# A change to a kernel

A Trainium2 kernel in raw Bass. Each change is traced through the code before it is run; then its result is given, and at the end why.

## The inputs

From the reference program:

~~~python
D_MODEL = 1024
BATCH = 1
SEQ = 256
DEPTH = 1
D_MIX = D_MODEL
D_CONV = D_MIX // 2
CONV_GROUPS = 8
D_GLA = D_MIX - D_CONV
GLA_HEADS = 4
HEAD_V = D_GLA // GLA_HEADS
HEAD_K = HEAD_V // 2
D_GLA_K = GLA_HEADS * HEAD_K
GATE_RANK = 16
GATE_NORMALIZER = 16.0
CHUNK = 64
D_FF = 2816
CONV_WIDTH = 3
EPS = 1e-6
SPLIT_SIZES = (D_CONV, D_CONV, D_CONV,
               D_GLA_K, D_GLA_K, D_GLA, D_GLA,
               GATE_RANK, GATE_RANK)
D_IN = sum(SPLIT_SIZES)
QBLK = 128
P_DIM = 256
MLA_HEADS = 8
Q_LORA = 256
KV_LORA = 128
NOPE_D = 64
ROPE_D = 32
V_D = 64
ROPE_THETA = 10000.0
ML_HEADS = 4
ML_HD = 128
ML_W = ML_HEADS * ML_HD
CONV_K = 4
MIX_W = MLA_HEADS * V_D + ML_W
IN_W = Q_LORA + KV_LORA + ROPE_D + ML_W + ML_W + ML_HEADS + ML_HEADS
N_GROUPS = 4
EXPERTS_PER_GROUP = 8
N_EXPERTS = N_GROUPS * EXPERTS_PER_GROUP
TOP_K = 2
D_EXPERT = 256
MOE_BLK = 128
_drawn_inputs = setup_inputs
def setup_inputs(seed=0):
    out = dict(first_inputs(seed))
    for name, value in second_inputs(seed + 1).items():
        if name != "x":
            out[name + "_2"] = value
    return out
def setup_inputs(seed=0):
    import zlib
    import numpy as np
    out = dict(_drawn_inputs(seed))
    spreads = {}
    factors = {'gate_bias_fwd': 2.871,
     'gate_bias_bwd': 2.804,
     'q_norm_g_2': 8.0,
     'kv_norm_g_2': 7.984,
     'conv_b_2': 3.882,
     'b_igate_2': 64.0,
     'mh_norm_g_2': 13.791,
     'ml_skip_2': 24.863,
     'b_router_group_2': 64.0,
     'b_router_expert_2': 42.057,
     'norm_ple_g_2': 64.0,
     'norm_ffn_g_2': 6.189}
    for name, (base, spread) in spreads.items():
        noise = np.random.default_rng([zlib.crc32(name.encode()), seed]).standard_normal(out[name].shape)
        drawn = base * np.exp(spread * noise) if base else spread * noise
        out[name] = jnp.asarray(drawn.astype(out[name].dtype))
    for name, factor in factors.items():
        out[name] = (out[name] * factor).astype(out[name].dtype)
    return out
~~~

## The kernel

This version passes the check below. Parts that the changes do not touch are left out, as marked.

~~~python
from contextlib import ExitStack
import numpy as np
import concourse.bass as bass
from concourse import mybir
F32 = mybir.dt.float32
F32R = mybir.dt.float32r
BF16 = mybir.dt.bfloat16
I32 = mybir.dt.int32
ALU = mybir.AluOpType
ACT = mybir.ActivationFunctionType
AX = mybir.AxisListType.X
P = 128
SEQ = 256
TB = SEQ // P
D = 1024
KD = D // P
# ... lines 17 to 47 left out
ROWS = (("norm_mix_pre", 8), ("norm_ffn_pre", 8), ("conv_a", 12), ("gate_bias_fwd", 2), ("gate_bias_bwd", 2),
        ("gla_head_norm", 1), ("norm_mix_g_2", 8), ("q_norm_g_2", 2), ("kv_norm_g_2", 1), ("conv_w_2", 16),
        ("conv_b_2", 4), ("mh_norm_g_2", 4), ("ml_skip_2", 4), ("norm_ffn_g_2", 8), ("norm_ple_g_2", 8))
def build(nc, a, out):
    with ExitStack() as ctx:
        sems = {}
        STEPS = {
            "pe_mix1": (("lr_done", 1), ("q_done", 1), ("pre_done", 2), ("k_done", 1), ("v_done", 2), ("gc_done", 2),
                        ("scores_done", 4), ("kot_done", 2), ("gv_done", 2), ("kv_done", 3), ("gb_done", 2),
                        ("o_done", 2), ("go_done", 2), ("onT_done", 2)),
# ... lines 58 to 79 stand in the diff
            base = 0
            for step, count in steps:
                shared[step] = (group, base)
                base += count
        def at(name, n):
            return n + shared[name][1] if name in shared else n
        def sig(name):
            name = shared[name][0] if name in shared else name
            if name not in sems:
                sems[name] = ctx.enter_context(nc.semaphore(name))
            return sems[name]
        def sb(name, shape, dt=F32):
            return ctx.enter_context(nc.sbuf_tensor(name, shape, dt))
        ps = ctx.enter_context(nc.psum_tensor("ps", [P, 8, 512], F32))
        x_tok = sb("x_tok", [P, TB, D])
# ... lines 95 to 97 left out
        hT = hh[:, TB * D:2 * TB * D].rearrange("p (k t) -> p k t", k=KD)
# ... lines 99 to 103 left out
        ident = sb("ident", [P, P])
        ones = sb("ones", [P, P])
# ... lines 106 to 110 left out
        stat = sb("stat", [P, 64])
# ... lines 112 to 115 left out
        arena = sb("arena", [P, NAR])
# ... lines 117 to 126 left out
        off = [0]
        def take(n):
            o = off[0]
            off[0] += n
            assert off[0] <= NAR, off
            return arena[:, o:o + n]
        def v3(t, a_):
            return t.rearrange("p (a b) -> p a b", a=a_)
# ... lines 135 to 151 left out
        off[0] += -off[0] % 8
        Q_IN = off[0]
# ... lines 154 to 161 left out
        wlr = v3(take(48 * KD), KD)
# ... lines 163 to 168 left out
        h1 = [v3(rounded("h1_high", junk_at, 0, 2 * D), KD), v3(rounded("h1_low", hh_at, 0, 2 * D), KD)]
        y1 = [v3(rounded("y1_high", arena_at, Q_IN, 2 * D), KD), v3(rounded("y1_low", hh_at, 2 * D, 2 * D), KD)]
        off[0] = 0
        iot = take(SEQ)
        ustrict = take(P)
        wr = v3(take(288), KD)
        brt = take(36)
# ... lines 176 to 179 left out
        off[0] += -off[0] % 8
        cwp = [take(12) for _ in range(2)]
        bns = v3(take(48), 8)
# ... lines 183 to 190 stand in the diff
        FRONT = NAR - 4 * UNIT
        assert off[0] <= FRONT
        off[0] = FRONT
        uact = [v3(take(512), 2) for _ in range(2)]
        gact = [v3(take(512), 2) for _ in range(2)]
        cgt = [v3(take(512), 2) for _ in range(2)]
        cvt = [v3(take(512), 2) for _ in range(2)]
        KEEP = off[0]
        assert (arena_at // 4 + KEEP) % 8 == 0
        w_up_hl = [v4(t, 4, KD) for t in split_pair("w_up", arena_at, KEEP, 4096)]
        uact_hl = [v4(t, 2, 2) for t in split_pair("uact", arena_at, KEEP + 8192, 1024)]
        hT_hl = [v3(t, KD) for t in split_pair("hT", W_at, 0, 2048)]
# ... lines 203 to 205 left out
        off[0] = KEEP
        csq = take(256)
        nmax, nmaxh, rsum = (v3(take(16), TB) for _ in range(3))
        off[0] += 208
# ... lines 210 to 220 left out
        assert off[0] <= KEEP + UNIT
        off[0] = KEEP + UNIT
# ... lines 223 to 226 left out
        assert off[0] <= KEEP + 2 * UNIT
        off[0] = KEEP + 2 * UNIT
# ... lines 229 to 232 left out
        assert off[0] <= NAR
        off[0] = FRONT
# ... lines 235 to 237 left out
        assert off[0] <= KEEP
# ... lines 239 to 249 left out
        ucol = stat[:, 52:60]
# ... lines 251 to 254 left out
        off[0] = ROUTE
        RK = v3(take(64), 2)
        WK = v3(take(64), 2)
        rint = take(16).bitcast(I32)
# ... lines 259 to 265 stand in the diff
        rgt = take(56)
        pT = v3(take(512), 2)
        assert off[0] <= PTOK
# ... lines 269 to 272 left out
        assert 768 <= ROUTE and TEMP + 512 <= off[0] - 512
        sg = arena[:, PTOK:PTOK + 256]
        aT = v3(arena[:, PTOK + 256:PTOK + 512], 2)
        SC = mask2[:].rearrange("p a t -> p (a t)")
        xg = v3(junk[:], KD)
        Yp = v3(gbc[:], 2)
# ... lines 279 to 336 left out
        def _(sp):
            for b in range(TB):
                sp.dma_start(x_tok[:, b, :], a["x"][0, b * P:(b + 1) * P, :]).then_inc(sig("x_landed"), 16)
# ... lines 340 to 368 left out
            sp.wait_ge(sig("x_ready"), 2)
            for dst, src in ((wr[:, :, 0:N_GRP], a["w_router_group_2"][0].rearrange("(k p) n -> p k n", p=P)),
                             (wr[:, :, N_GRP:36], a["w_router_expert_2"][0].rearrange("(k p) n -> p k n", p=P)),
                             (brt[:, 0:N_GRP], a["b_router_group_2"][0:1, :].broadcast_to([P, N_GRP])),
                             (brt[:, N_GRP:36], a["b_router_expert_2"][0:1, :].broadcast_to([P, N_EXP])),
# ... lines 374 to 376 left out
                             (ptok, a["p_2"][0, 0].rearrange("(b p) c -> p b c", p=P))):
# ... lines 378 to 393 left out
            def load_chunk(n):
                g, j = divmod(chunk_of(n), CPG)
                sp.dma_start(ring(n), w_moe[g, j]).then_inc(sig(f"ring{n % RING}_landed"), 16)
# ... lines 397 to 403 stand in the diff
            for n in range(RING, NITEM):
                g, j = divmod(n - RING, CPG)
                if j == 0:
# ... lines 407 to 427 left out
        def _(pool):
            pool.memset(ident[:], 0.0).then_inc(sig("cleared"), 1)
            pool.memset(ones[:], 1.0).then_inc(sig("cleared"), 1)
# ... lines 431 to 437 left out
            pool.affine_select(out=ident[:], in_=ident[:], compare_op=ALU.not_equal, fill=1.0, base=0,
# ... lines 439 to 449 left out
            pool.wait_ge(sig("x_ready"), 2)
            n = 0
            for t, v in ((sel4, 0.0), (cmask, 0.0), (ustrict, 1.0), (onesr[0:4], 1.0), (quarter[:, 0, :], 0.0), (quarter[:, 1, :], 0.25)):
# ... lines 453 to 463 left out
            pool.affine_select(out=sel4[0:4], in_=sel4[0:4], compare_op=ALU.not_equal, fill=-1.0, base=0,
                               pattern=[[-1, 4], [0, P]], channel_multiplier=1).then_inc(sig("const2"), 1)
            pool.wait_ge(sig("const2"), 1)
            pool.affine_select(out=cmask[:, 0:P], in_=cmask[:, 0:P], compare_op=ALU.is_ge, fill=NEG, base=0,
                               pattern=[[1, P]], channel_multiplier=-1).then_inc(sig("const2"), 1)
            pool.wait_ge(sig("const2"), 2)
# ... lines 470 to 475 stand in the diff
            pool.memset(vext[:, :, :, 128:129], 1.0).then_inc(sig("edges_ready"), 1)
            pool.memset(v2[:, :, :, VD:VD + 1], 1.0).then_inc(sig("edges_ready"), 1)
            pool.wait_ge(sig("edges_ready"), 3)
# ... lines 479 to 489 left out
                pool.wait_ge(sig("sel_built"), 6 + n)
            pool.tensor_copy(selr, selw).then_inc(sig("sel_built"), 1)
            pool.wait_ge(sig("sel_built"), 8)
# ... lines 493 to 498 stand in the diff
                count[0] += 1
                ins.then_inc(sig("act_chain"), 1)
                act.wait_ge(sig("act_chain"), count[0])
            act.dma_start(prow[0:NROW, :], a["rows"]).then_inc(sig("rows_landed"), 16)
            act.dma_start(frow3, a["conv_ffn"][0].rearrange("t (r c) -> r t c", c=P)).then_inc(sig("frow_landed"), 16)
            def norm(r, halves=range(TB)):
                for b in halves:
                    if r == 0:
                        act.wait_ge(sig("x_landed"), 32)
                    else:
                        act.wait_ge(sig("x_ready"), 2 * (r - 1) + b + 1)
                    link(act.activation(junk[:], x_tok[:, b, :], ACT.Square, scale=D ** -0.5,
                                        accum_out=stat[:, 4 * r + b:4 * r + b + 1]))
                    if r == 0 and b == 0:
                        act.wait_ge(sig("cleared"), 8)
                    act.activation(stat[:, 4 * r + 2 + b:4 * r + 3 + b], stat[:, 4 * r + b:4 * r + b + 1], ACT.Sqrt,
                                   bias=epsc[:]).then_inc(sig("std_ready"), 1)
            def hand_over(r, b):
                n = 2 * r + b
                for h in range(2):
# ... lines 519 to 522 left out
                    act.activation(junk[:, 512 * h:512 * h + 512], ps[:, 4 + 2 * b + h, :], ACT.Square, scale=D ** -0.5,
                                   accum_out=stat[:, 60 + h:61 + h]).then_inc(sig("ysq_ready"), 1)
                act.wait_ge(sig("yms_ready"), n + 1)
                act.activation(stat[:, 42 + 4 * r + b:43 + 4 * r + b], stat[:, 40 + 4 * r + b:41 + 4 * r + b], ACT.Sqrt)\
# ... lines 527 to 530 left out
                for h in range(2):
                    act.wait_ge(sig("xh_ready"), 2 * n + h + 1)
                    act.activation(junk[:, 512 * h:512 * h + 512], x_tok[:, b, 512 * h:512 * h + 512], ACT.Square, scale=D ** -0.5,
                                   accum_out=stat[:, 62 + h:63 + h]).then_inc(sig("xhsq_ready"), 1)
                act.wait_ge(sig("xms_ready"), n + 1)
                act.activation(stat[:, c + 2:c + 3], stat[:, c:c + 1], ACT.Sqrt).then_inc(sig("std_ready"), 1)
                act.wait_ge(sig("rstd_ready"), n + 1)
                act.mul(hn[:, b, 512:D], x_tok[:, b, 512:D], stat[:, c + 2:c + 3]).then_inc(sig("hn_half"), 1)
            def round_h(j):
                b, h = divmod(j, 2)
                act.wait_ge(sig("hT_ready"), 4 + j + 1)
                o = (slice(None), slice(4 * h, 4 * h + 4), slice(b * P, b * P + P))
                act.copy(hT_hl[0][o], hT[o]).then_inc(sig("hT_high"), 1)
# ... lines 544 to 546 left out
            for j in range(4):
                b, h = divmod(j, 2)
                act.wait_ge(sig("hT_ready"), j + 1)
                o = (slice(None), slice(4 * h, 4 * h + 4), slice(b * P, b * P + P))
                act.copy(h1[0][o], hT[o]).then_inc(sig("h1_high"), 1)
            def round_panel(n, chunks=range(4)):
# ... lines 553 to 555 left out
                for c in chunks:
                    act.copy(piece(panel_hl(n)[0], n, c), piece(panel(n), n, c)).then_inc(sig("dense_high"), 1)
            round_panel(0)
            act.wait_ge(sig("lr_done"), at("lr_done", 1))
            act.copy(lr[0:48], ps[0:48, 2, 0:SEQ]).then_inc(sig("lr_ready"), 1)
# ... lines 561 to 568 left out
            act.copy(kT, ps[:, 6, :]).then_inc(sig("k_ready"), 1)
            round_panel(2)
            for b in range(TB):
                act.wait_ge(sig("v_done"), at("v_done", b + 1))
                act.copy(v_tok[:, b, :], ps[:, (7, 2)[b], :]).then_inc(sig("v_ready"), 1)
# ... lines 574 to 580 left out
            for h in range(2):
                act.wait_ge(sig("gc_done"), at("gc_done", h + 1))
                act.copy(gcT[:, 2 * h:2 * h + 2, :], ps[:, 3 + h, :]).then_inc(sig("gc_ready"), 1)
            round_panel(4)
            for b in range(TB):
                act.wait_ge(sig("kot_done"), at("kot_done", b + 1))
                act.copy(kot[:, b], ps[:, b, :]).then_inc(sig("kot_ready"), 1)
            round_panel(5)
            for h in range(2):
                act.wait_ge(sig("gb_done"), at("gb_done", h + 1))
                act.copy(gbT[:, 2 * h:2 * h + 2, :], ps[:, 2 + h, :]).then_inc(sig("gb_ready"), 1)
# ... lines 592 to 595 left out
            act.copy(y1[0][:, 0:4, :], yT[:, 0:4, :]).then_inc(sig("y1_high"), 1)
            act.wait_ge(sig("oms_ready"), at("oms_ready", 1))
            act.activation(stat[:, 28:36], stat[:, 20:28], ACT.Sqrt, scale=1.0 / P, bias=epsc[:]).then_inc(sig("ostd_ready"), 1)
# ... lines 599 to 605 left out
            for b in range(TB):
                act.wait_ge(sig("yb_ready"), at("yb_ready", b + 1))
                o = (slice(None), slice(4, 8), slice(b * P, b * P + P))
                act.copy(y1[0][o], yT[o]).then_inc(sig("y1_high"), 1)
# ... lines 610 to 615 left out
            def split_up(p, q, h):
                act.wait_ge(sig(f"up_landed{q}"), h * 32 + 32)
                for c in range(4):
# ... lines 619 to 621 left out
                    act.copy(w_up_hl[0][:, c], U[q][:, :, g, i * P:(i + 1) * P]).then_inc(sig("up_high"), 1)
            def conv_mlp(p, q, h, more=True):
# ... lines 624 to 635 left out
                for i in range(2):
                    if not (isinstance(p, int) and p == 0):
                        act.wait_ge(sig("down_used"), p * 2 + i)
                    act.copy(w_dn_hl[0][:, i], DN[q][:, i]).then_inc(sig("down_high"), 1)
# ... lines 640 to 642 left out
                act.copy(uact_hl[0][:, q], uact[q]).then_inc(sig("uact_high"), 1)
            act.wait_ge(sig("x_ready"), 2)
# ... lines 645 to 654 left out
            for i in range(2):
                act.wait_ge(sig("up_used"), p * 4 + 2 * i + 1)
                act.copy(last_dn[0][i], DN[0][:, i]).then_inc(sig("down_high"), 1)
# ... lines 658 to 664 left out
                act.copy(uact_hl[0][:, 0, i], uact[0][:, i]).then_inc(sig("uact_high"), 1)
# ... lines 666 to 676 left out
            act.activation(stat[:, 48:52], stat[:, 48:52], ACT.Sqrt, bias=epsc[:]).then_inc(sig("cstd_ready"), 1)
# ... lines 678 to 680 left out
            for h in range(2):
                act.wait_ge(sig("xm_done"), at("xm_done", h + 1))
                act.copy(xmT[:, 2 * h:2 * h + 2, 3:259], v3(ps[:, 6 + h, :], 2)).then_inc(sig("xm_ready"), 1)
# ... lines 684 to 692 left out
            for hp in range(4):
                act.wait_ge(sig("ka_done"), at("ka_done", hp + 1))
                act.copy(kTa[0:64, 2 * hp:2 * hp + 2, :], v3(ps[0:64, 4 + hp, :], 2)).then_inc(sig("kn_ready"), 1)
            for b in range(TB):
                act.wait_ge(sig("v2_done"), at("v2_done", b + 1))
                act.copy(v2[:, b, :, 0:VD], v3(ps[:, b, :], A_HEADS)).then_inc(sig("v2_ready"), 1)
            for h in range(2):
                act.wait_ge(sig("mq_done"), at("mq_done", h + 1))
                act.copy(mqT[:, 2 * h:2 * h + 2, :], v3(ps[:, 2 + h, :], 2)).then_inc(sig("mq_ready"), 1)
# ... lines 702 to 709 left out
            for b in range(TB):
                act.wait_ge(sig("mv_done"), at("mv_done", b + 1))
                act.copy(vext[:, b, :, 0:128], v3(ps[:, 4 + b, :], 4)).then_inc(sig("mv_ready"), 1)
            act.wait_ge(sig("nt_done"), at("nt_done", 1))
            act.wait_ge(sig("sel_built"), 5)
            for r in (0, 64):
                act.copy(nm[r:r + A_HEADS], ps[r:r + A_HEADS, 7, 0:256]).then_inc(sig("nm_high"), 1)
            for h in range(M_HEADS):
                act.activation(xcT[:, h, :], xcT[:, h, :], ACT.Copy, scale=par_c("ml_skip_2", h)).then_inc(sig("skip_ready"), 1)
            for n, (kb, h, heads) in enumerate(ST):
                act.wait_ge(sig("st_done"), n + 1)
                act.activation((EA, EB)[kb][:, h:h + heads, :], v3(ps[:, n % 2, :], heads), ACT.Exp).then_inc(sig("e_ready"), 1)
            act.activation(small[:, 8:9], epsc[:], ACT.Sqrt).then_inc(sig("table_ready"), 1)
            for b in range(TB):
                act.wait_ge(sig("oT_done"), at("oT_done", b + 1))
# ... lines 725 to 730 stand in the diff
            act.wait_ge(sig("msub_ready"), at("msub_ready", 1))
            act.activation(sm[4], sm[4], ACT.Exp).then_inc(sig("rt_exp"), 1)
            act.wait_ge(sig("rounds_ready"), 1)
            for name in ("sc_ready", "sg_ready", "ypa_ready", "ypb_ready", "aT_ready"):
                act.sem_inc(sig(name), 1)
            def act_step(n):
# ... lines 737 to 739 left out
                act.copy(SC, ps[:, 0, 0:256]).then_inc(sig("sc_ready"), 1)
                act.wait_ge(sig("at_done"), n + 2)
                act.copy(aT, v3(ps[:, 3, 0:256], 2)).then_inc(sig("aT_ready"), 1)
                act.wait_ge(sig("downw_used"), n * DNC + 2 * DNC)
                act.copy(Yp[:, 1, :], ps[:, 2, :]).then_inc(sig("ypb_ready"), 1)
                act.copy(Yp[:, 0, :], ps[:, 3, :]).then_inc(sig("ypa_ready"), 1)
# ... lines 746 to 755 left out
            for b in range(TB):
                act.wait_ge(sig("rple_ready"), b + 1)
                for half in range(2):
                    act.wait_ge(sig("pg_done"), 2 * b + half + 1)
                    act.activation(sgate[:, b, 512 * half:512 * half + 512], ps[:, 4 + 2 * b + half, :],
                                   ACT.Sigmoid, scale=stat[:, 18 + b:19 + b]).then_inc(sig("sgate_ready"), 1)
# ... lines 762 to 771 left out
        def _(dve):
            def link(ins, count=[0]):
                count[0] += 1
                ins.then_inc(sig("dve_chain"), 1)
                dve.wait_ge(sig("dve_chain"), count[0])
# ... lines 777 to 782 left out
            def norm(r, gain):
# ... lines 784 to 789 left out
                for j in range(4):
                    b, h = divmod(j, 2)
                    dve.wait_ge(sig("hT_done"), 4 * r + j + 1)
                    dve.tensor_tensor(hT[:, 4 * h:4 * h + 4, b * P:(b + 1) * P],
                                      ps[:, h, :].rearrange("p (k t) -> p k t", k=4),
                                      par_c(gain, 4 * h, 4).unsqueeze(2).broadcast_to([P, 4, P]),
                                      ALU.mult).then_inc(sig("hT_ready"), 1)
            def turn_out(r, gain, j):
# ... lines 798 to 800 left out
                dve.tensor_tensor(hT[:, 4 * h:4 * h + 4, b * P:(b + 1) * P], v3(ps[:, bank, :], 4),
                                  par_c(gain, 4 * h, 4).unsqueeze(2).broadcast_to([P, 4, P]), ALU.mult).then_inc(sig("hT_ready"), 1)
            def hand_over(r, gain):
                dve.wait_ge(sig("gbc_landed"), 16 * (r + 1))
                for b in range(TB):
# ... lines 806 to 822 left out
                    for h in range(2):
                        o = (slice(None), b, slice(512 * h, 512 * h + 512))
                        dve.scalar_tensor_tensor(x_tok[o], hn[o], ry, x_tok[o], ALU.mult, ALU.add).then_inc(sig("xh_ready"), 1)
                    dve.wait_ge(sig("xh_ready"), 2 * n + 2)
                    dve.sem_inc(sig("x_ready"), 1)
# ... lines 828 to 834 left out
                    dve.reciprocal(stat[:, c + 2:c + 3], stat[:, c + 2:c + 3]).then_inc(sig("rstd_ready"), 1)
# ... lines 836 to 840 left out
            def lower_h(j):
# ... lines 842 to 844 left out
                dve.tensor_tensor(hT_hl[1][o], hT[o], hT_hl[0][o].bitcast(F32), ALU.subtract).then_inc(sig("hT_low"), 1)
            norm(0, "norm_mix_pre")
            for j in range(4):
# ... lines 848 to 850 left out
                dve.tensor_tensor(h1[1][o], hT[o], h1[0][o].bitcast(F32), ALU.subtract).then_inc(sig("h1_low"), 1)
# ... lines 852 to 877 left out
            dve.sem_inc(sig("rest_ready"), 1)
# ... lines 879 to 903 left out
            for k in range(3):
# ... lines 905 to 916 left out
                dve.sem_inc(sig("S_ready"), 1)
# ... lines 918 to 935 left out
            dve.tensor_reduce(stat[:, 20:28], v3(osq.rearrange("p a t -> p (a t)"), 8), AX, ALU.add).then_inc(sig("oms_ready"), 1)
# ... lines 937 to 995 left out
            dve.sem_inc(sig("tap_done"), 1)
            dve.sem_inc(sig("uact_ready"), 1)
# ... lines 998 to 1029 left out
            dve.wait_ge(sig("const2"), 3)
# ... lines 1031 to 1045 left out
            dve.sem_inc(sig("ang_ready"), 1)
# ... lines 1047 to 1116 left out
            dve.sem_inc(sig("warg_all"), 1)
# ... lines 1118 to 1175 left out
            dve.sem_inc(sig("mvar_ready"), 1)
            dve.wait_ge(sig("mstd_ready"), 1)
            link(dve.reciprocal(mstd, mstd))
            for b in range(TB):
                for h in range(M_HEADS):
                    v = hmt[:, b, h * P:(h + 1) * P]
                    dve.tensor_scalar(v, v, mmv[:, 2 * h + b, 0:1], mstd[:, 2 * h + b:2 * h + b + 1],
                                      ALU.subtract, ALU.mult).then_inc(sig("hmn_ready"), 1)
            dve.wait_ge(sig("skip_ready"), at("skip_ready", 4))
            for b in range(TB):
                dve.wait_ge(sig("hmT_done"), at("hmT_done", b + 1))
                y = hT[:, 4:8, b * P:(b + 1) * P]
                link(dve.tensor_tensor(y, v3(ps[:, 2 + b, :], 4),
# ... lines 1189 to 1217 stand in the diff
            def wide(t, n):
                return t.unsqueeze(2).broadcast_to([P, 2, n])
            def first_max(vals, top, hot, io, n):
                link(dve.tensor_reduce(top, vals, AX, ALU.max))
                link(dve.tensor_tensor(hot, vals, wide(top, n), ALU.is_equal))
# ... lines 1223 to 1230 stand in the diff
            em = e32[0]
            link(dve.tensor_tensor(em.rearrange("p b (g e) -> p b g e", g=N_GRP),
                                   el_.rearrange("p b (g e) -> p b g e", g=N_GRP),
                                   g4[2].unsqueeze(3).broadcast_to([P, 2, N_GRP, EPG]), ALU.add))
# ... lines 1235 to 1254 stand in the diff
                                   marks.unsqueeze(1).broadcast_to([P, NGRP8, MAXR - 1]), ALU.is_gt))
            link(dve.tensor_reduce(rtab[:, 0:8], v3(rgt, 8), AX, ALU.add))
# ... lines 1257 to 1264 stand in the diff
            def dve_step(n, g, r):
                e0 = COLS * g
                rank = RK[:, :, e0:e0 + COLS].unsqueeze(3).broadcast_to([P, 2, COLS, CAP])
                wt = WK[:, :, e0:e0 + COLS].unsqueeze(3).broadcast_to([P, 2, COLS, CAP])
                slots = iot[:, bass.ds(r * CAP, CAP)].unsqueeze(1).unsqueeze(1).broadcast_to([P, 2, COLS, CAP])
                hot4, oh4, ohw4 = (t.rearrange("p b (c s) -> p b c s", c=COLS) for t in (hot, OH, OHW))
                scale = stat[:, 14:16].unsqueeze(2).broadcast_to([P, 2, COLS * CAP])
# ... lines 1272 to 1279 left out
                for h, name in ((0, "a"), (1, "b")):
                    dve.wait_ge(sig(f"gx{name}_done"), n + 2)
                    dve.tensor_tensor(xg[:, 4 * h:4 * h + 4, :], v3(ps[:, h, :], 4),
                                      par_c("norm_ffn_g_2", 4 * h, 4).unsqueeze(2).broadcast_to([P, 4, P]),
# ... lines 1284 to 1287 left out
            for g in range(NGRP8):
                if g == NGRP8 - 1:
                    for q in range(4):
                        b, half = divmod(q, 2)
# ... lines 1292 to 1298 left out
            for b in range(TB):
                dve.wait_ge(sig("moe_done"), b + 1)
                dve.tensor_tensor(x_tok[:, b, :], x_tok[:, b, :],
                                  ps[:, 4 + 2 * b:6 + 2 * b, :].rearrange("p a b -> p (a b)"), ALU.add).then_inc(sig("x_ready"), 1)
            turned(4, "norm_ple_g_2")
            for b in range(TB):
                dve.wait_ge(sig("std_ready"), 2 * 4 + b + 1)
                dve.reciprocal(stat[:, 18 + b:19 + b], stat[:, 18 + b:19 + b]).then_inc(sig("rple_ready"), 1)
            dve.wait_ge(sig("pw_ready"), 4)
            for b in range(TB):
                for half in range(2):
# ... lines 1310 to 1312 left out
                    dve.tensor_tensor(x_tok[o], x_tok[o], sgate[o], ALU.add).then_inc(sig("xo_ready"), 1)
# ... lines 1314 to 1323 left out
        def _(pe):
# ... lines 1325 to 1331 left out
            def norm(r):
                for j in range(4):
                    b, h = divmod(j, 2)
                    pe.wait_ge(sig("hn_ready"), 2 * r + b + 1)
                    if j >= 2:
                        pe.wait_ge(sig("hT_ready"), 4 * r + j - 1)
# ... lines 1338 to 1340 left out
                pe.wait_ge(sig("hT_ready"), 4 * r + 4)
# ... lines 1342 to 1472 left out
            pe.wait_ge(sig("x_ready"), 2)
# ... lines 1474 to 1496 left out
            pe.sem_inc(sig("down_used"), 1)
# ... lines 1498 to 1512 left out
            pe.sem_inc(sig("mlp_done"), 2)
            pe.wait_ge(sig("a2_landed"), 16)
            for b in range(TB):
                turn_h(2, b)
                pe.wait_ge(sig("hT_ready"), 4 * 2 + 2 * b + 2)
# ... lines 1518 to 1522 left out
            pe.sem_inc(sig("a2_used"), 1)
# ... lines 1524 to 1533 left out
            pe.sem_inc(sig("xm_used"), 1)
# ... lines 1535 to 1551 left out
            pe.sem_inc(sig("zw_used"), 1)
# ... lines 1553 to 1589 left out
            pe.sem_inc(sig("uq_used"), 1)
# ... lines 1591 to 1601 left out
            pe.wait_ge(sig("krope_spread"), 1)
# ... lines 1603 to 1637 left out
            def turned_scores(n):
# ... lines 1639 to 1643 left out
                else:
                    pe.wait_ge(sig("e_ready"), at("e_ready", n - 1))
# ... lines 1646 to 1653 left out
            def attend(n):
                b, hq, bank = PV[n]
                pe.wait_ge(sig("e_ready"), at("e_ready", 3 * hq + 2 + b))
# ... lines 1657 to 1691 left out
            for b in range(TB):
                pe.wait_ge(sig("o_ready"), 3 + b)
                for k in range(4):
                    last = pe.transpose(ps[:, b, k * P:(k + 1) * P], otok[:, b, k * P:(k + 1) * P], ident[:])
                last.then_inc(sig("oT_done"), 1)
            def turn_hm():
                pe.wait_ge(sig("hmn_ready"), at("hmn_ready", 8))
                for b in range(TB):
                    for h in range(M_HEADS):
                        last = pe.transpose(ps[:, 2 + b, h * P:(h + 1) * P], hmt[:, b, h * P:(h + 1) * P], ident[:])
                    last.then_inc(sig("hmT_done"), 1)
            def out_product(b, half, ks):
                for k in ks:
                    last = pe.matmul(ps[:, 4 + 2 * b + half, :], hT[:, k, b * P:(b + 1) * P], PAN[4 + half][:, k, :],
                                     start=(k == 0), stop=(k == KD - 1))
                return last
            pe.wait_ge(sig("pm_ready"), 4)
            for b in range(TB):
                pe.wait_ge(sig("at_ready"), at("at_ready", b + 1))
                for half in range(2):
                    pe.wait_ge(sig(f"wo{half}_landed"), 16)
# ... lines 1713 to 1750 stand in the diff
            pe.wait_ge(sig("rounds_ready"), 1)
            pe.wait_ge(sig("step_clear"), 2)
            for name, n in (("gxa_done", 1), ("gxb_done", 1), ("oht_done", 1), ("at_done", 1), ("upw_used", UPC), ("downw_used", DNC)):
                pe.sem_inc(sig(name), n)
            def landed_chunk(n):
                pe.wait_ge(sig(f"ring{n % RING}_landed"), 16 * (n // RING + 1))
            def gather(n):
                pe.wait_ge(sig("oh_ready"), n + 2)
                pe.wait_ge(sig("sc_ready"), n + 1)
                for h, name in ((0, "a"), (1, "b")):
                    pe.wait_ge(sig(f"xg{name}_ready"), n + 1)
                    for k in range(4 * h, 4 * h + 4):
                        for b in range(TB):
                            last = pe.matmul(ps[:, h, (k % 4) * P:(k % 4 + 1) * P], x_tok[:, b, k * P:(k + 1) * P], OH[:, b, :],
                                             start=(b == 0), stop=(b == 1))
                    last.then_inc(sig(f"gx{name}_done"), 1)
            def expert_up(n, g):
                pe.wait_ge(sig("ypb_ready"), n + 1)
                for j in range(UPC):
# ... lines 1770 to 1772 left out
                    for kk in range(2):
                        k = 2 * j + kk
                        for c in range(COLS):
                            last = pe.matmul(ps[CAP * c:CAP * c + CAP, 2, :], xg[:, k, CAP * c:CAP * c + CAP],
                                             up_chunk(CPG * g + j)[:, c, kk, :], start=(k == 0), stop=(k == KD - 1))
# ... lines 1778 to 1813 left out
            def ple_product(done):
                pe.wait_ge(sig("pT_ready"), at("pT_ready", 1))
# ... lines 1816 to 1818 left out
                for q in range(4):
                    b, half = divmod(q, 2)
                    if q >= 2:
                        pe.wait_ge(sig("pw_ready"), q - 1)
                    for k in range(2):
                        last = pe.matmul(ps[:, q % 2, :], pT[:, k, b * P:(b + 1) * P], wple[:, k, 512 * half:512 * half + 512],
# ... lines 1825 to 1828 left out
            for g in range(NGRP8):
                if g == NGRP8 - 1:
                    ple_product(begun)
                rounds = pe.value_load(rint[0:1, g:g + 1], min_val=1, max_val=MAXR)
                with pe.Fori(0, rounds) as r:
# ... lines 1834 to 1840 stand in the diff
                    landed_chunk(NCHUNK + 1 + half)
                    for k in range(KD):
                        last = pe.matmul(ps[:, 4 + 2 * b + half, :], hT[:, k, b * P:(b + 1) * P], wpg[half][:, k, :],
                                         start=(k == 0), stop=(k == KD - 1))
# ... lines 1845 to 1850 left out
def kernel(**inputs):
# ... lines 1852 to 1858 left out
    laid_out["rows"] = _np.concatenate([_np.asarray(inputs[name]).reshape(-1, P) for name, _ in ROWS])
# ... lines 1860 to 1863 left out
    lr = _np.asarray(inputs["w_in"])[0][:, C_LR:C_LR + 32].reshape(KD, P, 32).transpose(1, 0, 2)
    laid_out["w_lr"] = _np.concatenate([lr[:, :, 0:16], lr[:, :, 0:16], lr[:, :, 16:32]], axis=2)
    w2 = _np.asarray(inputs["w_in_2"])[0]
    laid_out["w_a2"] = _np.concatenate([w2[:, 0:C2_XM], w2[:, C2_I:C2_I + 8]], axis=1).reshape(KD, P, C2_XM + 8).transpose(1, 0, 2)
# ... lines 1868 to 1879 left out
~~~

## The check

Each version is built for the chip and then run in the instruction-level simulator with its race detector on. The run must end, and the outputs must be finite and agree with the reference within bounds. A version can fail by a data race, a semaphore race, a deadlock, NaN or inf, wrong values, a read of memory that it has not written, or a refusal by the build. The simulator fills memory that was never written with NaN and refuses most reads of bytes that still belong to an earlier tile. The race detector takes semaphore waits and drains, with what follows from them, as order. Queue order serves between TensorE's matmuls and transposes, except in the row-tile case below; on another engine it does not order a compute instruction's write after an earlier compute instruction's read, whatever the distance. It also counts as data races, when nothing orders them, two engines on one PSUM bank and 32-partition quadrant, reads included; two matmuls from different row tiles of one tiling mode into one bank and quadrant; and two Pool instructions in which different Q7 cores both read or both write the same 16 partitions, the cores being counted from each operand's start partition. A wait on an engine's compute instruction covers its earlier compute instructions. Most reads of SBUF or PSUM bytes last written under another tensor's name are refused, padding included.

## Change 1, to the kernel above

~~~diff
--- before.py
+++ after.py
@@ -58,22 +58,21 @@
             "pe_mix2": (("c_done", 2), ("xm_done", 2), ("cT_done", 2), ("turned_done", 1), ("z2_done", 2),
                         ("gT_done", 1), ("negM_done", 2), ("qa_done", 4), ("ka_done", 4), ("v2_done", 2),
                         ("mq_done", 2), ("sa_done", 6), ("mk_done", 2), ("mv_done", 2), ("nt_done", 1)),
-            "pe_route": (("oT_done", 2), ("hmT_done", 2), ("y2_done", 2), ("logits_done", 1), ("pT_done", 1), ("rank_done", 1)),
+            "pe_route": (("oT_done", 2), ("hmT_done", 2), ("pT_done", 1), ("y2_done", 2), ("logits_done", 2), ("rank_done", 1)),
             "act_mix1": (("lr_ready", 1), ("q_ready", 1), ("ln_ready", 1), ("k_ready", 1), ("v_ready", 2),
                          ("exp_ready", 4), ("gc_ready", 2), ("kot_ready", 2), ("gb_ready", 2),
                          ("osq_ready", 1), ("ostd_ready", 1), ("sgo_ready", 2)),
             "act_mix2": (("cs_ready", 1), ("cstd_ready", 1), ("gln_ready", 1), ("xm_ready", 2), ("sz_ready", 2),
                          ("xc_ready", 4), ("qn_ready", 4), ("kn_ready", 4), ("v2_ready", 2), ("mq_ready", 2),
                          ("floor_ready", 1), ("wexp_ready", 4), ("mk_ready", 2), ("mv_ready", 2), ("nm_high", 2),
-                         ("skip_ready", 4), ("e_ready", 6), ("at_ready", 2)),
+                         ("skip_ready", 4), ("e_ready", 6), ("at_ready", 2), ("pT_ready", 1)),
             "dve_mix1": (("z_ready", 2), ("rest_half", 1), ("cum_ready", 1), ("qk_ready", 6), ("PT_ready", 4),
                          ("m_ready", 2), ("conv_a", 9), ("ya_ready", 1), ("oms_ready", 1), ("on_ready", 2),
                          ("yb_ready", 2)),
             "dve_mix2": (("gz_ready", 2), ("cn_ready", 4), ("gk_ready", 4), ("cT_ready", 2), ("kr_ready", 1), ("csq_ready", 1),
                          ("gi_ready", 1), ("gates_ready", 1), ("conv2_done", 4), ("ucol_ready", 1), ("qr_ready", 4),
                          ("max_ready", 12), ("nmax_ready", 1), ("nm_ready", 1)),
-            "dve_route": (("hmn_ready", 8), ("ym_ready", 2), ("rt_clear", 2), ("pT_ready", 1), ("gsub_ready", 1),
-                          ("msub_ready", 1), ("sel_ready", 1)),
+            "dve_route": (("hmn_ready", 8), ("ym_ready", 2), ("gsub_ready", 1), ("sel_ready", 1), ("msub_ready", 1)),
         }
         shared = {}
         for group, steps in STEPS.items():
@@ -183,8 +182,9 @@
         ROUTE = off[0]
         sel4 = v3(take(512), 4)
         cmask = take(256)
-        off[0] += 256
         onesr = take(256)
+        off[0] += 144
+        counts = take(P).bitcast(BF16)
         ptok = v3(take(512), 2)
         PTOK = off[0] - 512
         frow3 = hn[0:44, 0, 0:3 * P].rearrange("r (t c) -> r t c", t=3)
@@ -259,7 +259,10 @@
         TEMP = off[0]
         rtab = take(16)
         Lg = v3(take(72), 2)
-        e32 = [v3(take(64), 2) for _ in range(6)]
+        e32 = [v3(take(64), 2) for _ in range(3)]
+        chosen = v3(take(32).bitcast(BF16), 2)
+        ranks = e32[0]
+        off[0] += 80
         g4 = [v3(take(8), 2) for _ in range(4)]
         sm = [take(2) for _ in range(12)]
         rcnt = take(8)
@@ -397,7 +400,7 @@
             for n, (name, count) in enumerate((("xm_used", 1), ("zw_used", 1), ("uq_used", 1), ("st_done", 6),
                                                ("pv_done", 4), ("at_ready", at("at_ready", 2)), ("num_done", 4),
                                                ("ym_ready", at("ym_ready", 2)), ("wo_used", 1), ("wo_used", 1),
-                                               ("logits_done", at("logits_done", 1)))):
+                                               ("logits_done", at("logits_done", 2)))):
                 sp.wait_ge(sig(name), count)
                 load_chunk(n)
             sp.wait_ge(sig("rounds_ready"), 1)
@@ -470,6 +473,10 @@
             pool.affine_select(out=ustrict, in_=ustrict, compare_op=ALU.is_gt, fill=0.0, base=0,
                                pattern=[[1, P]], channel_multiplier=-1).then_inc(sig("const2"), 1)
             pool.wait_ge(sig("const2"), 3)
+            pool.tensor_copy(counts[:, 0:P], ustrict).then_inc(sig("const2"), 1)
+            pool.wait_ge(sig("const2"), 4)
+            pool.memset(counts[:, P:2 * P], 1.0).then_inc(sig("const2"), 1)
+            pool.wait_ge(sig("const2"), 5)
             pool.wait_ge(sig("mlp_done"), 1)
             pool.memset(xmT[:, :, 0:3], 0.0).then_inc(sig("edges_ready"), 1)
             pool.wait_ge(sig("edges_ready"), 1)
@@ -493,6 +500,11 @@
             pool.wait_ge(sig("kr_ready"), at("kr_ready", 1))
             pool.tensor_copy(kTa[64:128, 1:A_HEADS, :], kTa[64:128, 0:1, :].broadcast_to([2 * ROPE, A_HEADS - 1, SEQ]))\
                 .then_inc(sig("krope_spread"), 1)
+            pool.wait_ge(sig("y2_done"), at("y2_done", 2))
+            pool.wait_ge(sig("krope_spread"), 1)
+            pool.memset(Yp, 0.0).then_inc(sig("step_clear"), 1)
+            pool.wait_ge(sig("step_clear"), 1)
+            pool.memset(SC, 0.0).then_inc(sig("step_clear"), 1)
         @block.scalar
         def _(act):
             def link(ins, count=[0]):
@@ -725,6 +737,8 @@
                 act.copy(hT[:, 0:4, b * P:(b + 1) * P], v3(ps[:, b, :], 4)).then_inc(sig("at_ready"), 1)
             act.wait_ge(sig("mvar_ready"), 1)
             act.activation(mstd, mstd, ACT.Sqrt, bias=epsc[:]).then_inc(sig("mstd_ready"), 1)
+            act.wait_ge(sig("pT_done"), at("pT_done", 1))
+            act.copy(pT, v3(ps[:, 0, :], 2)).then_inc(sig("pT_ready"), 1)
             norm(3)
             act.wait_ge(sig("gsub_ready"), at("gsub_ready", 1))
             act.activation(g4[1], g4[1], ACT.Exp).then_inc(sig("rt_exp"), 1)
@@ -1189,29 +1203,24 @@
                                        par_c("mh_norm_g_2", 0, 4).unsqueeze(2).broadcast_to([P, 4, P]), ALU.mult))
                 link(dve.tensor_tensor(y, y, xcT[:, :, b * P:(b + 1) * P], ALU.add))
                 dve.tensor_tensor(y, y, szT[:, :, b * P:(b + 1) * P], ALU.mult).then_inc(sig("ym_ready"), 1)
-            for b in range(TB):
-                dve.wait_ge(sig("y2_done"), at("y2_done", b + 1))
-                dve.tensor_tensor(x_tok[:, b, :], x_tok[:, b, :],
-                                  ps[:, 4 + 2 * b:6 + 2 * b, :].rearrange("p a b -> p (a b)"), ALU.add).then_inc(sig("x_ready"), 1)
-            def turned(r, gain):
-                for j in range(4):
+            def turned(r, gain, js=range(4)):
+                for j in js:
                     b, h = divmod(j, 2)
                     dve.wait_ge(sig("hT_done"), 4 * r + j + 1)
                     dve.tensor_tensor(hT[:, 4 * h:4 * h + 4, b * P:(b + 1) * P],
                                       ps[:, j, :].rearrange("p (k t) -> p k t", k=4),
                                       par_c(gain, 4 * h, 4).unsqueeze(2).broadcast_to([P, 4, P]),
                                       ALU.mult).then_inc(sig("hT_ready"), 1)
-            turned(3, "norm_ffn_g_2")
+            for b in range(TB):
+                dve.wait_ge(sig("y2_done"), at("y2_done", b + 1))
+                dve.tensor_tensor(x_tok[:, b, :], x_tok[:, b, :],
+                                  ps[:, 4 + 2 * b:6 + 2 * b, :].rearrange("p a b -> p (a b)"), ALU.add).then_inc(sig("x_ready"), 1)
+                turned(3, "norm_ffn_g_2", (2 * b, 2 * b + 1))
             for b in range(TB):
                 dve.wait_ge(sig("std_ready"), 2 * 3 + b + 1)
                 link(dve.reciprocal(stat[:, 14 + b:15 + b], stat[:, 14 + b:15 + b]))
-            dve.memset(RK, -1.0).then_inc(sig("rt_clear"), 1)
-            dve.memset(WK, 0.0).then_inc(sig("rt_clear"), 1)
-            dve.wait_ge(sig("rt_clear"), at("rt_clear", 2))
-            dve.wait_ge(sig("logits_done"), at("logits_done", 1))
-            for b in range(TB):
-                link(dve.scalar_tensor_tensor(Lg[:, b, :], ps[:, 0, 36 * b:36 * b + 36], stat[:, 14 + b:15 + b], brt,
-                                              ALU.mult, ALU.add))
+                dve.wait_ge(sig("logits_done"), at("logits_done", b + 1))
+                link(dve.scalar_tensor_tensor(Lg[:, b, :], ps[:, b, 0:36], stat[:, 14 + b:15 + b], brt, ALU.mult, ALU.add))
             gl_, el_ = Lg[:, :, 0:N_GRP], Lg[:, :, N_GRP:36]
             io4 = iot[:, 0:N_GRP].unsqueeze(1).broadcast_to([P, 2, N_GRP])
             io32 = iot[:, 0:N_EXP].unsqueeze(1).broadcast_to([P, 2, N_EXP])
@@ -1223,8 +1232,6 @@
                 link(dve.scalar_tensor_tensor(hot, hot, -64.0, io, ALU.mult, ALU.add))
                 link(dve.tensor_reduce(sm[11], hot, AX, ALU.min))
                 link(dve.tensor_tensor(hot, hot, wide(sm[11], n), ALU.is_equal))
-            dve.wait_ge(sig("pT_done"), at("pT_done", 1))
-            dve.tensor_copy(pT, v3(ps[:, 1, :], 2)).then_inc(sig("pT_ready"), 1)
             first_max(gl_, sm[0], g4[0], io4, N_GRP)
             dve.tensor_tensor(g4[1], gl_, wide(sm[0], N_GRP), ALU.subtract).then_inc(sig("gsub_ready"), 1)
             link(dve.tensor_scalar(g4[2], g4[0], -NEG, NEG, ALU.mult, ALU.add))
@@ -1235,20 +1242,18 @@
             first_max(em, sm[1], e32[1], io32, N_EXP)
             link(dve.scalar_tensor_tensor(em, e32[1], 3 * NEG, em, ALU.mult, ALU.add))
             first_max(em, sm[2], e32[2], io32, N_EXP)
+            dve.tensor_tensor(chosen, e32[1], e32[2], ALU.add).then_inc(sig("sel_ready"), 1)
             dve.tensor_tensor(sm[4], sm[2], sm[1], ALU.subtract).then_inc(sig("msub_ready"), 1)
             dve.wait_ge(sig("rt_exp"), 2)
             link(dve.tensor_reduce(sm[5], g4[1], AX, ALU.add))
             link(dve.scalar_tensor_tensor(sm[5], sm[4], 1.0, sm[5], ALU.add, ALU.mult))
             link(dve.reciprocal(sm[6], sm[5]))
             link(dve.tensor_tensor(sm[7], sm[6], sm[4], ALU.mult))
-            dve.tensor_tensor(e32[3], e32[1], e32[2], ALU.add).then_inc(sig("sel_ready"), 1)
             link(dve.tensor_tensor(e32[1], e32[1], wide(sm[6], N_EXP), ALU.mult))
             link(dve.tensor_tensor(e32[2], e32[2], wide(sm[7], N_EXP), ALU.mult))
             link(dve.tensor_tensor(WK, e32[1], e32[2], ALU.add))
             dve.wait_ge(sig("rank_done"), at("rank_done", 1))
             dve.wait_ge(sig("sel_ready"), at("sel_ready", 1))
-            link(dve.scalar_tensor_tensor(e32[4], v3(ps[:, 3, 0:64], 2), 1.0, e32[3], ALU.add, ALU.mult))
-            link(dve.tensor_scalar(RK, e32[4], -1.0, None, ALU.add))
             link(dve.tensor_reduce(rcnt, ps[:, 3, 64:96].rearrange("p (g c) -> p g c", c=COLS), AX, ALU.max))
             marks = iot.rearrange("p (m t) -> p m t", t=CAP)[:, 1:MAXR, 0]
             link(dve.tensor_tensor(v3(rgt, 8), rcnt.unsqueeze(2).broadcast_to([P, NGRP8, MAXR - 1]),
@@ -1257,8 +1262,8 @@
             link(dve.tensor_scalar(rtab[:, 0:8], rtab[:, 0:8], 1.0, None, ALU.add))
             link(dve.tensor_tensor_scan(rtab[:, 8:16], ones[:, 0:8], rtab[:, 0:8], 0.0, ALU.mult, ALU.add))
             dve.tensor_copy(rint, rtab).then_inc(sig("rounds_ready"), 1)
-            dve.memset(Yp, 0.0).then_inc(sig("step_clear"), 1)
-            dve.memset(SC, 0.0).then_inc(sig("step_clear"), 1)
+            link(dve.scalar_tensor_tensor(ranks, v3(ps[:, 3, 0:64], 2), 1.0, chosen, ALU.add, ALU.mult))
+            link(dve.tensor_scalar(RK, ranks, -1.0, None, ALU.add))
             dve.wait_ge(sig("rounds_ready"), 1)
             for name in ("hot_ready", "oh_ready", "ohw_ready", "xga_ready", "xgb_ready", "a_ready"):
                 dve.sem_inc(sig(name), 1)
@@ -1713,38 +1718,46 @@
                     out_product(b, half, range(4))
                 if b == 0:
                     turn_hm()
-            for b in range(TB):
-                pe.wait_ge(sig("ym_ready"), at("ym_ready", b + 1))
-                for half in range(2):
-                    last = out_product(b, half, range(4, KD))
-                last.then_inc(sig("y2_done"), 1)
-            pe.wait_ge(sig("y2_done"), at("y2_done", 2))
-            pe.sem_inc(sig("wo_used"), 1)
-            def turn_x(r):
-                for j in range(4):
-                    b, h = divmod(j, 2)
+            for k in range(2):
+                for b in range(TB):
+                    last = pe.transpose(ps[:, 0, 256 * k + P * b:256 * k + P * b + P], ptok[:, b, k * P:(k + 1) * P], ident[:])
+            last.then_inc(sig("pT_done"), 1)
+            def turn_x(r, b):
+                for h in range(2):
+                    j = 2 * b + h
                     pe.wait_ge(sig("x_ready"), 2 * (r - 1) + b + 1)
                     for k in range(4):
                         last = pe.transpose(ps[:, j, k * P:(k + 1) * P], x_tok[:, b, (4 * h + k) * P:(4 * h + k + 1) * P], ident[:])
                     last.then_inc(sig("hT_done"), 1)
-            turn_x(3)
-            for b in range(TB):
-                pe.wait_ge(sig("hT_ready"), 4 * 3 + 2 * b + 2)
+            def logits(b):
                 for k in range(KD):
-                    last = pe.matmul(ps[:, 0, 36 * b:36 * b + 36], hT[:, k, b * P:(b + 1) * P], wr[:, k, :],
-                                     start=(k == 0), stop=(k == KD - 1))
-            last.then_inc(sig("logits_done"), 1)
-            for k in range(2):
-                for b in range(TB):
-                    last = pe.transpose(ps[:, 1, 256 * k + P * b:256 * k + P * b + P], ptok[:, b, k * P:(k + 1) * P], ident[:])
-            last.then_inc(sig("pT_done"), 1)
+                    if k % 4 == 0:
+                        pe.wait_ge(sig("hT_ready"), 4 * 3 + 2 * b + k // 4 + 1)
+                    if k == 0 and b == 0:
+                        pe.wait_ge(sig("hT_ready"), 4 * 3 + 2)
+                    last = pe.matmul(ps[:, b, 0:36], hT[:, k, b * P:(b + 1) * P], wr[:, k, :], start=(k == 0), stop=(k == KD - 1))
+                last.then_inc(sig("logits_done"), 1)
+            pe.wait_ge(sig("ym_ready"), at("ym_ready", 1))
+            for half in range(2):
+                last = out_product(0, half, range(4, KD))
+            last.then_inc(sig("y2_done"), 1)
+            pe.wait_ge(sig("ym_ready"), at("ym_ready", 2))
+            out_product(1, 0, range(4, KD))
+            pe.wait_ge(sig("pT_ready"), at("pT_ready", 1))
+            turn_x(3, 0)
+            out_product(1, 1, range(4, KD)).then_inc(sig("y2_done"), 1)
+            pe.wait_ge(sig("y2_done"), at("y2_done", 2))
+            pe.sem_inc(sig("wo_used"), 1)
+            logits(0)
+            turn_x(3, 1)
+            logits(1)
+            tri, every = counts[:, 0:P], counts[:, P:2 * P]
             pe.wait_ge(sig("sel_ready"), at("sel_ready", 1))
-            pe.wait_ge(sig("hT_ready"), 4 * 3 + 4)
-            pe.matmul(ps[:, 3, 0:32], ustrict, e32[3][:, 0, :], start=True, stop=True)
-            pe.matmul(ps[:, 3, 32:64], ones[:], e32[3][:, 0, :], start=True, stop=False)
-            pe.matmul(ps[:, 3, 32:64], ustrict, e32[3][:, 1, :], start=False, stop=True)
-            pe.matmul(ps[:, 3, 64:96], ones[:], e32[3][:, 0, :], start=True, stop=False)
-            pe.matmul(ps[:, 3, 64:96], ones[:], e32[3][:, 1, :], start=False, stop=True).then_inc(sig("rank_done"), 1)
+            pe.matmul(ps[:, 3, 0:32], tri, chosen[:, 0, :], start=True, stop=True)
+            pe.matmul(ps[:, 3, 32:64], every, chosen[:, 0, :], start=True, stop=False)
+            pe.matmul(ps[:, 3, 32:64], tri, chosen[:, 1, :], start=False, stop=True)
+            pe.matmul(ps[:, 3, 64:96], every, chosen[:, 0, :], start=True, stop=False)
+            pe.matmul(ps[:, 3, 64:96], every, chosen[:, 1, :], start=False, stop=True).then_inc(sig("rank_done"), 1)
             pe.wait_ge(sig("x_ready"), 6)
             for n in range(4):
                 pe.matmul(ps[:, 4 + n, :], zb[:, 0:P], zb[:], start=True, stop=False, skip_group_check=True)
@@ -1834,7 +1847,8 @@
                     pe_step(begun + r, g)
                 begun = pe.value_load(rint[0:1, 8 + g:9 + g], min_val=1, max_val=NGRP8 * MAXR)
             scatter(begun, "moe_done")
-            turn_x(4)
+            for b in range(TB):
+                turn_x(4, b)
             for b in range(TB):
                 pe.wait_ge(sig("hT_ready"), 4 * 4 + 2 * b + 2)
                 for half in range(2):
~~~

### Trace

1. The hunks, in order.
- STEPS: `pT_done` moves before `y2_done`, `logits_done` counts 2, `pT_ready` moves from dve_route to act_mix2's end, `rt_clear` goes, and `sel_ready` comes before `msub_ready`.
- Arena: the 256 gap before `onesr` becomes 144 words plus `counts` (128 words, 256 BF16) after it.
- Arena: `e32` drops to 3, `chosen` is 32 words viewed as 64 BF16, `ranks = e32[0]`, and 80 words are skipped.
- sp: the last early ring load waits `logits_done` 2.
- Pool: `counts` is written after `ustrict`; `Yp` and `SC` are cleared after `y2_done`.
- ACT: copies `pT` from bank 0.
- DVE: `turned` is split per block, logits are read from bank b, the RK/WK memsets go, `chosen` is formed, RK is computed after `rounds_ready`, and the Yp/SC memsets go.
- PE: pT transposes come early, `turn_x(r, b)` and `logits(b)` interleave with `out_product`, and the rank matmuls use BF16.
- PE tail: `turn_x(4, b)` loops.

2. Space. The old layout is a 256 gap then `onesr` 256, 512 in all. The new one is 256 + 144 + 128 = 528, so `ptok` moves up by 16 words. `PTOK = off[0] - 512` moves too. The old `e32` used 384 words; the new total is 192 + 32 + 80 = 304, so everything after it falls by 80 relative to TEMP. Is `assert off[0] <= PTOK` kept? ROUTE to PTOK grows by 16 and the route list shrinks by 80, so yes. `768 <= ROUTE` is unchanged, and `TEMP + 512 <= off[0] - 512` is judged right after lines 269-272, which are left out. If `off[0]` there ends at the `pT` end, TEMP to the end is 16+72+304+32+24+8, then `rgt` 56 and `pT` 512. That sum is 1024, and the assertion needs 1024. It holds exactly, and the skip of 80 looks sized for it.

3. Alignment and FRONT. `off[0] <= FRONT` gains 16 words; the total cannot be formed. `counts` starts after 512+256+256+144 words, on a word boundary, and the bitcast doubles 128 words to 256 BF16, so `counts[:, 0:P]` and `counts[:, P:2*P]` are in range. `chosen` is [P, 2, 32] BF16.

4. Does `counts` sit over live bytes? The route tensors start at ROUTE: RK 64, WK 64, `rint` 16, then TEMP. The old 256 gap after `cmask` now holds `onesr`, and `counts` lies at ROUTE+1168 to ROUTE+1296. With nothing else between `rint` and `rtab`, TEMP would be ROUTE+144 and `pT` would run ROUTE+656 to ROUTE+1168. Thus `pT` ends exactly where `counts` begins, which explains the 144. `pT` then covers `cmask` from ROUTE+656 and `onesr` at ROUTE+768 to ROUTE+1024. Those are all arena views, one tensor name, so the name rule is met.

5. `pT` is now written earlier. Is `onesr` or `cmask` still being read when ACT writes `pT`? The ACT copy waits `pT_done`, raised by PE transposes queued after `out_product` on both blocks and `turn_hm`. `sel4` serves PE matmuls, which come before `e_ready` on PE; the printed `attend(n)` waits `e_ready`. PE completes matmuls in program order, so `pT_done` covers earlier TensorE reads. `cmask` and `onesr` may be read by DVE in mix2 at lines left out, and `hmn_ready` 8, which `turn_hm` awaited, lies behind those reads on DVE. The overlap closes.

6. Is the `pT` copy's source clean? The transposes write bank 0, columns 0 to 511. `v3(ps[:, 0, :], 2)` gives [P, 2, 256], matching 256k + 128b. Bank 0 held oT of block 0, read by ACT's `act.copy(hT[:, 0:4, ...], v3(ps[:, b, :], 4))` raising `at_ready`. PE waited `at_ready` for b = 0 and 1 in the out_product loop ahead of these transposes, so that read has ended. `ptok` was loaded by sp long before; does PE wait for its landing? The old code also transposed `ptok` after no printed wait in that block; the landing of wr, brt and ptok shares some semaphore. The wait might be at the old logits in an unshown line, but the old block is printed whole: there is none. PE's `pm_ready` or other wait may cover it. The DMAs were issued after `x_ready` 2, before all of mix2. DVE's old `brt` read had no printed wait either, so a left-out wait in mix2 must cover it.

7. PE bank use in the interleave. `turn_x(3, 0)` writes banks 0 and 1 after `pT_ready`. Bank 0's ACT reader is done. Bank 1 held oT for block 1, released by `at_ready` 2. `turn_x(3, 0)` waits `x_ready` 2*2+0+1 = 5, raised by DVE after `y2_done` 1, which is already issued. It is no cycle: DVE adds block 0 from banks 4 and 5, while PE's `out_product(1, 0)` is in bank 6.
`out_product(1, 1)` writes bank 7, after which `y2_done` 2 releases DVE block 1. DVE in between runs `turned(3, ..., (0, 1))`, waiting `hT_done` 13 and 14, met by `turn_x(3, 0)`.

8. `turned(3, ..., (0,1))` writes `hT[:, 0:8, 0:128]` while PE may still run `out_product(1, 1)`, which reads `hT[:, 4:8, 128:256]`: disjoint columns. The block-0 columns were read by `out_product(0, …)`, before `y2_done` 1, which DVE awaited. For j = 2, 3 DVE waits `y2_done` 2 before its block-1 writes. The WAR closes.

9. `logits(0)`: at k = 0 it waits `hT_ready` 13 then 14, so both bank 0 and bank 1 reads by DVE are over before it writes bank 0. `turn_x(3, 1)` writes banks 2 and 3. Bank 2 and 3 held hmT, read by DVE before `ym_ready` 2, which PE awaited. `logits(1)` waits `hT_ready` 15, then 16 at k = 4, and writes bank 1; bank 1 readers ended at 14. The reads at `ps[:, b, 0:36]` wait `logits_done` b+1: for b = 0, DVE reads bank 0 while PE writes bank 1 or 2. Clean.

10. `norm(3)` on ACT now follows the pT copy. It waits `x_ready` 5 and writes `junk[:]`; its neighbour is the old line order. ACT's wait for `pT_done` comes before `norm(3)`, and PE's pT work needs nothing later from ACT. `stat` columns are unchanged. DVE's reciprocal and logits for b = 0 run before `std_ready` of b = 1; that one comes from ACT alone. No deadlock.

11. Pool. The new waits are `y2_done` 2 and `krope_spread` 1, the latter already raised by Pool itself. `Yp` is `v3(gbc[:], 2)`, `SC` is `mask2`. `gbc` served `hand_over`, whose readers finished before `x_ready` 4. `mask2` served mix1 or mix2 masks on DVE or ACT, and `y2_done` 2 rests on the final mixer products. `step_clear` reaches 2; PE waits 2 before the steps. Does Pool's `Yp` memset precede a left-out Pool wait? After it the Pool block ends as shown. Two memsets of different bytes are separated by `step_clear` 1, though the sem is incremented twice in order. DVE's own reads of SC-related data come from PE/ACT, whose first ACT write of SC follows PE matmuls behind `step_clear`. Closed.

12. `const2` rises from 3 to 5. DVE's printed `dve.wait_ge(sig("const2"), 3)` is still met at 3. Pool's later `edges_ready` waits are unaffected. PE's read of `counts` follows `sel_ready`, from DVE, whose printed `const2` wait is for 3. Who orders `counts` for PE? Pool's `edges_ready` and `krope_spread` increments follow the `const2` 4 and 5 waits, and PE waits `krope_spread` 1. Closed through that.

13. DVE `chosen` write precedes `sel_ready`; `e32[1]` and `e32[2]` are chained by `link`, and the rescaling of `e32[1]` comes after. Is that a WAR against the unlinked `chosen` read? `chosen` is followed by `msub_ready`, then links whose waits on later DVE instructions cover earlier ones; the first rescale follows them. `sm[4]` waits on `rt_exp`. PE matmul operands are both BF16, values 0, 1, exact, and PSUM is fp32.
`start=True` on 32:64 clears the bank's bits, while 0:32 keeps its data, as the Trainium skill's PSUM page says of `first_mm`. Bank 3's earlier reader is DVE j = 3, and PE awaited `hT_ready` 16 at `logits(1)`.

14. RK now comes after `rounds_ready`. `ranks = e32[0]` was `em`, last read by the chained `first_max`. PE starts after `rounds_ready`, but its `gather` waits `oh_ready`. Bank 3 is read by DVE for `ranks` after `rounds_ready`; does PE write bank 3 before then? `at` writes use bank 3 at the first step, after oh from DVE, issued after the links; `expert_up` too. Does `ple_product` wait `pT_ready`, and use banks 0 and 1? Both are idle. PE's zero matmuls on banks 4 to 7 wait `x_ready` 6. The RK memset lost its purpose, since RK is fully overwritten, as WK is.

15. The `rint`, RK and WK region lies over `sel4`, whose readers ended before. `sp` loads item 10 after `logits_done` 2, which covers the last `hT` read of `logits`. The removed `hT_ready` 16 wait reappears inside `logits(1)`.

16. Weighing. No step led to a failure. The riskiest access is PE's read of `counts`, closed by `pool.wait_ge(sig("const2"), 5)` ahead of `krope_spread`. The residual risk is in left-out lines around the arena overlap, above all the first bytes of `pT` over `cmask`. The forecast is that the version passes.

Verdict before the run: it passes the check (chance of passing: 73 in 100).

### Result

The version passed the check. It also gave the right result on a Trainium2 chip.

## Why change 1 passed

A near version produced NaN or inf:

~~~text
NonfiniteError: arena has 35 nan elements, 0.213623046875%
~~~

From that version to this one:

~~~diff
--- before.py
+++ after.py
@@ -263,5 +263,5 @@
         chosen = v3(take(32).bitcast(BF16), 2)
         ranks = e32[0]
-        off[0] += 176
+        off[0] += 80
         g4 = [v3(take(8), 2) for _ in range(4)]
         sm = [take(2) for _ in range(12)]
~~~

The change places two things tightly. `counts` begins 512+256+256+144 = 1168 words after ROUTE and spans 128 words. ACT now writes `pT` early, before PE's rank matmuls read `counts`.

From ROUTE, RK, WK and `rint` take 144. Then 16+72+192+32+80+32+24+8+56 = 512 follow, so `pT` runs from 656 to 1168 and ends exactly where `counts` begins. The line that keeps it right is `off[0] += 80`.

With `off[0] += 176`, `pT` would end at 1264. It would cover the first 96 words of `counts`: all 64 words of `tri` and half of `every`. `assert off[0] <= PTOK` would not object, because PTOK is ROUTE+1296.

The message fits: 35 elements at 0.213623046875% means 16384 = 128×128, the shape of `tri` and of `every`. The message does not name the operand; `tri`, the first one read, is likely. Reading fp32 words as BF16 turns 64×128 = 8192 low halves into near-random patterns. About one in 256 would have an all-ones exponent, roughly 32, close to 35.

The rule comes from the code: two `take` views of one arena may share words only if the earlier contents are dead before the later write. `counts` is still live when `act.copy(pT, ...)` runs. Semaphores can order that write and still not save the data.

The trace in hindsight. The forecast was right. Step 4 decided it: its sum, `pT` ending at ROUTE+1168 where `counts` starts, is correct, and its condition holds, since `TEMP` directly follows `rint`. Step 16 then named the order of `counts` as the riskiest access, and worried over the start of `pT`, although the near version broke at its end.

Step 9 is false in "while PE writes bank 1 or 2": DVE reads bank 0 only after `turned` for block 1 has waited `hT_done` 16, so bank 2's transposes are over and only bank 1 remains.

Steps 5, 6 and 11 rested on left-out lines for `cmask`, the `ptok` landing, `gbc` and `mask2`. Step 14's "Both are idle" is unsupported, since `gather` also writes banks 0 and 1. Its "`expert_up` too" is false if it is read as a use of bank 3, since the printed `expert_up` matmuls write bank 2. The simulator's pass settles these for the checker.

To carry over. When a change moves a write earlier into a hand-packed arena, add up both ends of the written view against every view still to be read, since a bound such as `assert off[0] <= PTOK` does not see a live neighbour below it.
